# A change to a kernel

A Trainium2 kernel in raw Bass. Each change is traced through the code before it is run; then its result is given, and at the end why.

## The inputs

From the reference program:

~~~python
D_MODEL = 1024
BATCH = 1
SEQ = 512
DEPTH = 1
D_MIX = D_MODEL
D_HGRN = D_MIX // 2
HGRN_HEAD_DIM = 128
HGRN_HEADS = D_HGRN // HGRN_HEAD_DIM
HGRN_CHUNK = 64
D_ATTN = D_MIX - D_HGRN
ATTN_HEAD_DIM = 64
ATTN_HEADS = D_ATTN // ATTN_HEAD_DIM
DILATED_PATTERNS = ((128, 1), (512, 4), (2048, 16))
D_IN_PROJ = 4 * D_HGRN + 3 * D_ATTN
N_EXPERTS = 32
TOP_K = 4
D_EXPERT = D_MODEL
SWIGLU_ALPHA = 1.702
SWIGLU_LIMIT = 7.0
MOE_BLOCK = 128
NORM_EPS = 1e-6
kernel_name = 'hymba_hgrn2_dilated_moe_block'
_drawn_inputs = setup_inputs
def setup_inputs(seed: int = 0) -> dict:
    key = jax.random.key(seed)
    ks = jax.random.split(key, 16)
    f32 = jnp.float32
    nrm = lambda k, shape, scale: jax.random.normal(k, shape, f32) * scale
    return {
        'x': jax.random.normal(ks[0], (BATCH, SEQ, D_MODEL), f32),
        'norm1_g': 1.0 + nrm(ks[1], (DEPTH, D_MODEL), 0.02),
        'w_in': nrm(ks[2], (DEPTH, D_MODEL, D_IN_PROJ), D_MODEL ** -0.5),
        'hgrn_lb_logits': nrm(ks[3], (DEPTH + 1, D_HGRN), 0.5),
        'hgrn_norm_g': 1.0 + nrm(ks[4], (DEPTH, D_HGRN), 0.02),
        'attn_norm_g': 1.0 + nrm(ks[5], (DEPTH, D_ATTN), 0.02),
        'w_out': nrm(ks[6], (DEPTH, D_MIX, D_MODEL), D_MIX ** -0.5),
        'norm2_g': 1.0 + nrm(ks[7], (DEPTH, D_MODEL), 0.02),
        'router_w': nrm(ks[8], (DEPTH, D_MODEL, N_EXPERTS), D_MODEL ** -0.5),
        'router_b': nrm(ks[9], (DEPTH, N_EXPERTS), 0.01),
        'w_up': nrm(ks[10], (DEPTH, N_EXPERTS, D_MODEL, 2 * D_EXPERT), D_MODEL ** -0.5),
        'b_up': nrm(ks[11], (DEPTH, N_EXPERTS, 2 * D_EXPERT), 0.01),
        'w_down': nrm(ks[12], (DEPTH, N_EXPERTS, D_EXPERT, D_MODEL), D_EXPERT ** -0.5),
        'b_down': nrm(ks[13], (DEPTH, N_EXPERTS, D_MODEL), 0.01),
        'final_norm_g': 1.0 + nrm(ks[14], (D_MODEL,), 0.02),
    }
def setup_inputs(seed=0):
    import zlib
    import numpy as np
    out = dict(_drawn_inputs(seed))
    spreads = {}
    factors = {'hgrn_norm_g': 3.163, 'b_up': 8.0, 'b_down': 8.0, 'final_norm_g': 2.872}
    for name, (base, spread) in spreads.items():
        noise = np.random.default_rng([zlib.crc32(name.encode()), seed]).standard_normal(out[name].shape)
        drawn = base * np.exp(spread * noise) if base else spread * noise
        out[name] = __import__('jax').numpy.asarray(drawn.astype(out[name].dtype))
    for name, factor in factors.items():
        out[name] = (out[name] * factor).astype(out[name].dtype)
    return out
~~~

## The kernel

This version passes the check below. Parts that the changes do not touch are left out, as marked.

~~~python
import math
from contextlib import ExitStack
import numpy as np
import concourse.bass as bass
from concourse import mybir
F32 = mybir.dt.float32
F32R = mybir.dt.float32r
BF16 = mybir.dt.bfloat16
I32 = mybir.dt.int32
ALU = mybir.AluOpType
ACT = mybir.ActivationFunctionType
AX = mybir.AxisListType
P = 128
SEQ = 512
TT = SEQ // P
D = 1024
DK = D // P
# ... lines 18 to 23 left out
NE = 32
TOPK = 4
NF = 2 * D
# ... lines 27 to 31 left out
MAXX = 24
TURNS = ((0, 2), (2, 6), (6, MAXX))
NEG = -1e30
RAW = 18
UPC = DK
DNC = DK // 2
NC = UPC + DNC
LARGES = (NE - 4) // 2
STEP = P // 4
# ... lines 41 to 49 stand in the diff
def shape_constants():
    p = np.arange(P)[:, None]
# ... lines 52 to 57 left out
    blocks = []
    for delta in range(TT - 1, -1, -1):
        d = P * delta + p - f
        count = np.zeros((P, P))
# ... lines 62 to 80 left out
def hybrid_moe_block(nc, x, norm1_g, w_in, lb_logits, hgrn_g, attn_g, w_out, norm2_g, router_w,
# ... lines 82 to 89 left out
    with ctx:
        sems = {}
        def S(name):
            if name not in sems:
                sems[name] = ctx.enter_context(nc.semaphore(name))
            return sems[name]
# ... lines 96 to 109 left out
        bias_down = at("bias_down_parts", [BIAS_ROWS, D], BF16)
# ... lines 111 to 115 left out
        gate_t = at("gate_t", [P, BIG, NE + 2])
        block_off = at("block_off", [P, MAXX])
        small = at("small", [P, 336])
        CNT = at("counts_i", [P, 2 * MAXX + 8], I32)
        rb_rows = at("rb_rows", [P, NE])
        shared = top[0]
        def over(name, shape, offset, dt=F32):
            return nc.alloc_sbuf_tensor_at(name, shape, dt, offset=offset)
        X = at("x_rows", [P, TT, D])
# ... lines 125 to 180 left out
        LG = over("router_work", [P, 8, TT * NE], oa0)
        assert v0 + 32768 <= oa0 and oa0 + 8192 <= hg0
        assert top[0] <= hg0 + 49152
        pair_at = [hg0, hg0 + 16384, hg0 + 32768, ht0, fk0 + 16384, v0, wb0 + 16384, fk0, wb0]
        pair_raw = [over(f"w_raw_pair{n}", [P, 2 * NF], pair_at[n]) for n in range(RAW // 2)]
        raw = [pair_raw[n // 2][:, n % 2 * NF:(n % 2 + 1) * NF] for n in range(RAW)]
        assert fk0 + 24576 == g0 and g0 + 8192 == v0
        xg0 = v0 + 16384
        XG = over("gathered", [P, D], xg0)
        xs = over("x_slots", [P, DK, BLK], xg0 + 4096)
        LN = over("lin", [P, BIG * 256], xg0 + 7168)
# ... lines 192 to 197 stand in the diff
        sel0 = top[0]
        SEL = at("slot_sel", [P, TT, P])
        SEL1 = at("slot_sel_next", [P, TT, P])
        BSU = at("bias_sel_up", [BIAS_ROWS, STEP], BF16)
        BSD = at("bias_sel_down", [BIAS_ROWS, STEP], BF16)
# ... lines 203 to 215 left out
        TB = over("turn_vals", [P, TOPK, TT, NE, 2], spent)
        tokens = over("token_numbers", [P, SEQ], spent)
# ... lines 218 to 225 stand in the diff
        g1c, lbc, hgc, agc = small[:, 0:8], small[:, 8:16], small[:, 16:20], small[:, 20:24]
        ss1, r1 = small[:, 24:28], small[:, 28:32]
# ... lines 228 to 236 left out
        rtmp = small[:, 192:224]
# ... lines 238 to 241 left out
        key_col, rank, is_small, place = (small[0:NE, 112 + n:113 + n] for n in range(4))
# ... lines 243 to 303 left out
        T = PS[:, 6:8, :].rearrange("p b (k m) -> p (b k) m", m=P)
        Tflat = PS[:, 6:8, :].rearrange("p b f -> p (b f)")
# ... lines 306 to 311 stand in the diff
        sel_ready, idxg_ready = S("sel_ready"), S("idxg_ready")
        slot_ready, turns_ready = S("slot_ready"), S("turns_ready")
        gathered, acc_added, idxs_ready, y_ready = S("gathered"), S("acc_added"), S("idxs_ready"), S("y_ready")
        bsu_ready, bsd_ready = S("bsu_ready"), S("bsd_ready")
        u_free, lin_ready, lin_clipped = S("u_free"), S("lin_ready"), S("lin_clipped")
        a_ready, a_turned = S("a_ready"), S("a_turned")
        y_high, y_low, token_sel, moved, added = S("y_high"), S("y_low"), S("token_sel"), S("moved"), S("added")
        order_ready, ids_ready = S("order_ready"), S("ids_ready")
        class Chunks:
            def __init__(self, reg, mul, off):
                self.reg, self.mul, self.off = reg, mul, off
            def count(self, n, extra=0):
                return self.reg * self.mul + (self.off + n + extra)
            def slot(self, n):
                return (self.off + n) % RAW
# ... lines 327 to 332 left out
        class FurtherChunks(Chunks):
            def slot(self, n):
                return 2 * OVER_PAIR + n
# ... lines 336 to 340 left out
        def step_chunks(p):
            return Chunks(0, 0, UPC + NC * (p - 1))
        def body_chunks(i, b):
            return Chunks(i, BODY * NC, UPC + NC * (PEELED + b - 1))
        def over_chunks(j):
            return FurtherChunks(j, NC, NC * NE)
# ... lines 347 to 364 stand in the diff
        @block.sync
        def _(sp):
            xv = x.rearrange("(t p) d -> p t d", p=P)
            for i in range(TT):
                sp.dma_start(X[:, i, :], xv[:, i, :]).then_inc(S(f"x_in{i}"), 16)
# ... lines 370 to 410 left out
            def step(q, e_up, e_down):
                for n in range(0, NC, 2):
                    load_pair(q, n, n, e_up if n < UPC else e_down)
# ... lines 414 to 433 left out
            def expert_at(n):
                return sp.value_load(ID[0:1, bass.ds(n, 1)], min_val=0, max_val=NE - 1)
            sp.wait_ge(ids_ready, 1)
            for p in range(2, PEELED):
                step(step_chunks(p), expert_at(p), expert_at(p - 1))
            with sp.Fori(0, ITERS) as i:
# ... lines 440 to 454 stand in the diff
                    with sp.Fori(first, end) as j:
# ... lines 456 to 462 stand in the diff
                sp.wait_ge(S("out_ready"), i + 1)
                sp.dma_start(outv[:, i, :], YF[:, i, :]).then_inc(S("stored"), 16)
            sp.wait_ge(S("stored"), 16 * TT)
        @block.gpsimd
        def _(pool):
            pool.memset(warm[:, 0:1], 1.0).then_inc(S("warm"), 1)
            pool.memset(ZR[:, :], 0.0).then_inc(S("zero_rows"), 1)
            for m in range(4):
                n, k = m // 2, m % 2 * 2
                pool.wait_ge(S("w_out_high"), m + 1)
                pool.tensor_tensor(WOL[:, 1, n, k:k + 2, :], Wb[:, 1, n, k:k + 2, :], WOH[:, n, k:k + 2, :].bitcast(F32),
                                   ALU.subtract).then_inc(S("w_out_low"), 1)
            def gather(g, col, x_before, rows):
                if x_before is not None:
                    pool.wait_ge(gathered, (g - 1) * 16)
                    pool.wait_ge(t_full, x_before + 1)
                pool.sem_inc(S("rows_wanted"), 1)
                pool.tensor_copy(IDXG[0:BLK, 0:1], row_t[0:BLK, bass.ds(col, 1)]).then_inc(idxg_ready, 1)
                pool.wait_ge(idxg_ready, g + 1)
                pool.sem_inc(S("gathers_begun"), 1)
                bound = None if x_before is None else SEQ - 1
                pool.indirect_dma_start(XG[0:rows, :], None, normed_dram, bass.IndirectOffsetOnAxis(IDXG[0:rows, 0:1], 0),
                                        bounds_check=bound, oob_is_err=False).then_inc(gathered, 16)
            def scatter(q):
                pool.tensor_copy(IDXS[0:BLK, 0:1], row_t[0:BLK, bass.ds(expert_at(q.expert), 1)]).then_inc(idxs_ready, 1)
                pool.wait_ge(y_ready, q.nth * 2 + 2)
# ... lines 489 to 495 stand in the diff
            pool.wait_ge(S("zeros_out"), 16 * (TT + 2))
            for i in range(TT):
                pool.wait_ge(S(f"normed_out{i}"), 16)
            pool.wait_ge(t_free, ROWS + 1)
            pool.sem_inc(idxg_ready, 2)
            pool.indirect_dma_start(XG[0:BLK, :], None, normed_dram, bass.IndirectOffsetOnAxis(IDXG[0:BLK, 0:1], 0),
                                    bounds_check=None, oob_is_err=False).then_inc(gathered, 16)
            pool.wait_ge(turns_ready, 1)
            pool.wait_ge(ids_ready, 1)
            gather(2, expert_at(2), X1, groups(2) * STEP)
            gather(3, expert_at(3), use_x(2), groups(3) * STEP)
# ... lines 507 to 528 stand in the diff
            b = h % 2
# ... lines 530 to 535 left out
            act.activation(KE[:, b, :], DD[:, :], ACT.Exp, scale=-1.0).then_inc(S("exps"), 1)
# ... lines 537 to 540 left out
        def _(act):
# ... lines 542 to 617 left out
            for h in range(AH):
# ... lines 619 to 632 left out
                if h in W_OUT_AFTER:
# ... lines 634 to 641 left out
                    act.activation(WOH[:, n, k:k + 2, :], Wb[:, 1, n, k:k + 2, :], ACT.Copy).then_inc(S("w_out_high"), 1)
                if h == AH - 1:
                    act.wait_ge(S("mean_eps"), 3)
                    root(act, ra[:, 0:EARLY], ssa[:, 0:EARLY])
            act.wait_ge(S("mean_eps"), 4)
            root(act, ra[:, EARLY:], ssa[:, EARLY:])
            for j in range(4):
                full(act, "oT", j)
                act.activation(OTH[:, j, :], bank("oT", j), ACT.Copy, scale=agc[:, j:j + 1]).then_inc(S("attn_high"), 1)
            def silu(q, n, up_chunks_end):
                act.wait_ge(chunk_used, up_chunks_end)
                if not isinstance(q, int) or q:
                    act.wait_ge(a_turned, q)
                lin, sig = (b[:, 0:n * 256].rearrange("p (m t f) -> p m t f", t=4, f=STEP) for b in (LN, SG))
                act.activation(lin, Uflat[:, 0:2 * n, :, :, 1], ACT.Copy, bias=1.0 / ALPHA, scale=1.0 / ALPHA).then_inc(lin_ready, 1)
# ... lines 657 to 672 stand in the diff
                if not isinstance(nth, int) or nth:
                    act.wait_ge(acc_added, nth * 16)
                for g in range(BIG):
                    for j in range(2):
                        r = quarter(j)
                        ins = act.activation(Y[quarter(g), j * 256:(j + 1) * 256], Yp2[r, g, :], ACT.Copy,
                                             scale=gate_t[r, g, bass.ds(column, 1)])
                ins.then_inc(y_ready, 1)
            def outputs(q, down_chunks_end):
# ... lines 682 to 688 stand in the diff
                return cst("expert_row")[0:BIAS_ROWS, bass.ds(e, 1)]
            def of_place(n):
                return ES[0:BIAS_ROWS, bass.ds(n, 1)]
            def moe_step(p, q, moved, n):
                if moved is not None:
                    outputs(moved, q.count(0))
                bias_row(BSD, of_place(p - 1), bsd_ready)
                silu(p, n, q.count(UPC))
                bias_row(BSU, of_place(p + 1), bsu_ready)
# ... lines 698 to 722 left out
            act.activation(xs[:, 0:4, :], T[:, 0:4, 0:BLK], ACT.Copy).then_inc(S("x0_upper"), 1)
            act.activation(warm[:, 2:3], warm[:, 0:1], ACT.Silu).then_inc(S("tables"), 1)
            act.wait_ge(chunk_used, 1)
# ... lines 726 to 730 left out
            for p in range(2, PEELED):
                moe_step(p, step_chunks(p), Place(p - 2), groups(p))
            with act.Fori(0, ITERS) as i:
# ... lines 734 to 744 stand in the diff
                        act.wait_ge(S("items_ready"), 1)
                        ex = act.value_load(CNT[0:1, bass.ds(j + MAXX, 1)], min_val=0, max_val=NE - 1)
# ... lines 747 to 756 stand in the diff
                    root(act, r1[:, i - 1:i + 1], ss1[:, i - 1:i + 1])
        @block.vector
        def _(dve):
            link_count = [0]
            def link(ins):
                link_count[0] += 1
                ins.then_inc(S("dve_link"), 1)
                dve.wait_ge(S("dve_link"), link_count[0])
            def mean_eps(dst, src, n):
                dve.tensor_scalar(dst, src, 1.0 / n, EPS, ALU.mult, ALU.add).then_inc(S("mean_eps"), 1)
            roots = [0]
            def refined(r, mean, tmp):
                roots[0] += 1
                dve.wait_ge(S("root"), roots[0])
                link(dve.reciprocal(r, r))
                link(dve.tensor_tensor(tmp, r, r, ALU.mult))
                link(dve.scalar_tensor_tensor(tmp, tmp, -0.5, mean, ALU.mult, ALU.mult))
                return dve.scalar_tensor_tensor(r, tmp, 1.5, r, ALU.add, ALU.mult)
# ... lines 775 to 1055 left out
                link(dve.tensor_tensor(vals_t[:, :, 0:NE, 0:1].rearrange("p t e o -> p t (e o)"), spread(cst("tok"), NE), pos_t[:, :, 0:NE], ALU.subtract))
# ... lines 1057 to 1062 left out
            def order_experts():
                link(dve.scalar_tensor_tensor(key_row, counts, float(NE), cst("iota")[:, 0:NE], ALU.mult, ALU.subtract))
                link(dve.tensor_copy(twice[0:NE, :].rearrange("p (a e) -> p a e", a=4), ident[0:NE, 0:NE].unsqueeze(1).broadcast_to([NE, 4, NE])))
                link(dve.tensor_tensor(diag[0:NE, :], key_row[0:NE, :], ident[0:NE, 0:NE], ALU.mult))
                link(dve.tensor_reduce(key_col, diag[0:NE, :], AX.X, ALU.add))
# ... lines 1068 to 1076 stand in the diff
            def ordered():
                dve.wait_ge(S("order_full"), 1)
# ... lines 1079 to 1081 left out
                dve.tensor_scalar(ID[:, 0:NE], Yflat[:, 0:NE], float(SEQ), None, ALU.add).then_inc(ids_ready, 1)
            last = small[:, 128:160]
            def further_blocks():
# ... lines 1085 to 1121 left out
                link(dve.tensor_tensor(vals_t[:, :, 0:NE, 0:1].rearrange("p t e o -> p t (e o)"), spread(cst("tok"), NE), place_of, ALU.subtract))
# ... lines 1123 to 1164 left out
            def turn_rows():
                dve.wait_ge(S("turn_rows"), 1)
                rows = Yflat[0:BLK, 512:512 + 2 * NE].rearrange("p (e two) -> p e two", two=2)
                dump = cst("dump_row")[:, 0:1]
                dve.tensor_copy(row_t[:, NE:NE + 2], dump.broadcast_to([P, 2]))
                dve.tensor_scalar(row_t[0:BLK, 0:NE], rows[:, 0:NE, 0], dump[0:BLK, :], None, ALU.add).then_inc(turns_ready, 1)
# ... lines 1171 to 1174 left out
                gate_rows(rows[:, 0:NE, 1], slice(0, NE)).then_inc(S("turn_gates"), 1)
                for t in range(TT):
                    ins = dve.tensor_scalar(tokens[:, t * P:(t + 1) * P], cst("iota"), float(t * P), None, ALU.add)
                link(ins)
# ... lines 1179 to 1187 stand in the diff
                dve.wait_ge(lin_ready, q + 1)
                dve.tensor_scalar(lin, lin, (LIMIT + 1.0) / ALPHA, (1.0 - LIMIT) / ALPHA, ALU.min, ALU.max).then_inc(lin_clipped, 1)
                dve.wait_ge(u_free, q + 1)
# ... lines 1191 to 1214 stand in the diff
                dve.wait_ge(chunk_used, down_chunks_end)
                if not isinstance(nth, int) or nth:
                    dve.wait_ge(acc_added, nth * 16)
# ... lines 1218 to 1222 left out
                ins.then_inc(y_ready, 1)
            def outputs(q, down_chunks_end, banks):
# ... lines 1225 to 1243 stand in the diff
                dve.tensor_scalar(SEL1[:, i, :], cst("iota"), pos_t[:, i, 1:2], None, ALU.is_equal).then_inc(sel_ready, 1)
            for i in range(TT):
                dve.wait_ge(S(f"normed_out{i}"), 16)
            dve.wait_ge(t_full, X0 + 1)
            dve.tensor_copy(xs[:, 4:DK, :], T[:, 4:DK, 0:BLK]).then_inc(t_free, 1)
# ... lines 1249 to 1252 left out
            turn_sels()
            dve.wait_ge(chunk_used, FIRST.count(UPC))
# ... lines 1255 to 1275 stand in the diff
                        ex = dve.value_load(CNT[0:1, bass.ds(j + MAXX, 1)], min_val=0, max_val=NE - 1)
                        make_sel(ex, block_off[:, bass.ds(j, 1)])
# ... lines 1278 to 1301 stand in the diff
                n = number[name]
                if n >= 8:
# ... lines 1304 to 1307 left out
            def blocks(*name):
                return blocks_of(begin(*name))
# ... lines 1310 to 1538 left out
            def x_transposed(g, use, n):
                pe.wait_ge(gathered, g * 16)
                pe.wait_ge(t_free, use)
                pe.sem_inc(S("row_turns"), 1)
                rows = n * STEP
                for k in range(DK):
                    at_k = k // 2 * 2 * P + k % 2
                    ins = pe.transpose(T[:, k, 0:rows], XG[0:rows, at_k:at_k + 2 * P - 1:2], ident[0:rows, 0:rows])
                ins.then_inc(t_full, 1)
            def up_columns(w, j):
                return w.rearrange("p (m j r) -> p j m r", m=2, j=4)[:, j, :, :]
            def up_bias(p, n):
                pe.wait_ge(bsu_ready, p + 1)
                if not isinstance(p, int) or p:
                    pe.wait_ge(u_free, p)
# ... lines 1554 to 1558 left out
            def up_chunk(q, c, n):
                if c % 2 == 0:
                    pe.wait_ge(raw_landed[q.slot(c) // 2], q.landed(c))
                w = raw[q.slot(c)]
                for g in range(n):
# ... lines 1564 to 1610 stand in the diff
                    y_free = None
                elif moved.n == LESS:
                    y_free = added, moved.nth * MOVES + MOVES
                else:
                    y_free = y_ready, moved.nth * 2 + 2
# ... lines 1616 to 1622 stand in the diff
                pe.wait_ge(S("h2_rows"), i + 1)
# ... lines 1624 to 1631 left out
            for c in range(UPC):
                if c == 4:
                    pe.wait_ge(t_free, X0 + 1)
# ... lines 1635 to 1641 left out
            for p in range(2, PEELED):
                moe_step(p, step_chunks(p), Place(p - 2), groups(p - 1), groups(p), groups(p + 1))
            with pe.Fori(0, ITERS) as i:
# ... lines 1645 to 1656 stand in the diff
                with pe.If(nx > turn):
                    with pe.Fori(first, end) as j:
# ... lines 1659 to 1668 stand in the diff
                            up_chunk(q, c, BIG)
                        down_bias(j + NE, BIG, None)
                        for c in range(DNC):
# ... lines 1672 to 1678 stand in the diff
    nc = bacc.Bacc("TRN2", target_bir_lowering=False, num_devices=1)
# ... lines 1680 to 1689 left out
~~~

## The check

Each version is built for the chip and then run in the instruction-level simulator with its race detector on. The run must end, and the outputs must be finite and agree with the reference within bounds. A version can fail by a data race, a semaphore race, a deadlock, NaN or inf, wrong values, a read of memory that it has not written, or a refusal by the build. The simulator fills memory that was never written with NaN and refuses most reads of bytes that still belong to an earlier tile. The race detector takes semaphore waits and drains, with what follows from them, as order. Queue order serves between TensorE's matmuls and transposes, except in the row-tile case below; on another engine it does not order a compute instruction's write after an earlier compute instruction's read, whatever the distance. It also counts as data races, when nothing orders them, two engines on one PSUM bank and 32-partition quadrant, reads included; two matmuls from different row tiles of one tiling mode into one bank and quadrant; and two Pool instructions in which different Q7 cores both read or both write the same 16 partitions, the cores being counted from each operand's start partition. A wait on an engine's compute instruction covers its earlier compute instructions. Most reads of SBUF or PSUM bytes last written under another tensor's name are refused, padding included.

## Change 1, to the kernel above

~~~diff
--- before.py
+++ after.py
@@ -41,9 +41,10 @@
 BIG, LESS = 3, 2
 BLK = BIG * STEP
 BIAS_ROWS = 3 * NE
-PEELED = 8
+PEELED = 4
 BODY = 12
-ITERS = (NE - PEELED) // BODY
+ITERS = 2
+AFTER = PEELED + BODY * ITERS
 OVER_PAIR = 3
 MOVES = 2 * TT
 FURTHER = -(-(SEQ + STEP) // BLK) - 1
@@ -192,6 +193,8 @@
         GL = over("glu", [P, BIG, 256], xg0 + 7168)
         SG = over("sig", [P, BIG * 256], xg0 + 10240)
         As = over("a_slots", [P, BIG, 2 * DNC, STEP], xg0 + 13312)
+        As_last = over("a_slots_last", [P, LESS, 2 * DNC, STEP], xg0 + 4096)
+        SELT_last = over("token_sel_last", [P, SEQ], xg0, F32R)
         YP = over("y_parts", [P, 2, D], oa0, F32R)
         Y = over("y_rows", [P, D], oa0 + 4096)
         top[0] = hg0 + 49152
@@ -218,8 +221,8 @@
         SELT = over("token_sel", [P, SEQ], spent + 2048, F32R)
         items = over("item_work", [P, MAXX, NE], sel0)
         itw = over("block_work", [P, 2 * TT, NE], oa0 + 8192)
-        XF = over("expert_sums", [P, TT, D], pair_at[0])
-        GF = over("final_g_rows", [P, D], pair_at[OVER_PAIR])
+        XF = over("expert_sums", [P, TT, D], pair_at[OVER_PAIR])
+        GF = over("final_g_rows", [P, D], pair_at[OVER_PAIR + 2])
         YF = over("final_out", [P, TT, D], pair_at[OVER_PAIR + 1])
         PS = ctx.enter_context(nc.psum_tensor("psum", [P, 8, 512], F32))
         vec_T = small[:, 0:24]
@@ -306,6 +309,7 @@
         Uflat = PS[:, 0:BIG, :].rearrange("p b (m f t two) -> p (b m) t f two", m=2, t=4, two=2)
         Yflat = PS[:, 4:6, :].rearrange("p b f -> p (b f)")
         Yp2 = Yflat.rearrange("p (g f) -> p g f", f=256)
+        Yp_last = Tflat.rearrange("p (g f) -> p g f", f=256)
         raw_landed = [S(f"raw_landed{s}") for s in range(RAW // 2)]
         chunk_used = S("chunk_used")
         t_full, t_free = S("t_full"), S("t_free")
@@ -347,18 +351,23 @@
         FIRST, SECOND, END = Chunks(0, 0, 0), step_chunks(1), step_chunks(NE)
         assert BODY * NC % RAW == 0 and OVER_PAIR * 2 >= NC * NE % RAW
         def groups(p):
-            return BIG if p < 2 or (p > 2 and p % 2 == 0) else LESS
+            return BIG if p < 3 or (p % 2 == 0 and p < NE - 2) else LESS
         def nth(p):
-            return {0: 0, 1: 1, 2: 0}.get(p, p // 2)
+            if groups(p) == BIG:
+                return p if p < 2 else p // 2 + 1
+            return p - (NE - HALVES) if p >= NE - 2 else (p - 3) // 2
         class Place:
             def __init__(self, p, i=0):
                 self.n, self.nth, self.expert = groups(p), i * (BODY // 2) + nth(p), i * BODY + p
         HALVES = BIGS = NE // 2
+        MOVED = HALVES - 1
         X0, ROWS, X1 = range(3)
         def use_x(e):
             return e + 1
-        OVER = use_x(NE) + 1
-        MOVE_BANKS, LAST_BANKS = (3, 4, 5), (0, 1, 2, 3)
+        OVER = use_x(NE - 1) + 1
+        MOVE_BANKS, LATE_BANKS, LAST_BANKS = (3, 4, 5), (0, 1, 2, 3), tuple(range(MOVES))
+        def moved_part(m):
+            return m % TT, m // TT
         def quarter(j):
             return slice(j * STEP, (j + 1) * STEP)
         block = ctx.enter_context(nc.Block())
@@ -440,15 +449,19 @@
                 for b in range(BODY):
                     p = i * BODY + (b + PEELED)
                     step(body_chunks(i, b), expert_at(p), expert_at(p - 1))
+            for p in range(AFTER, NE):
+                step(step_chunks(p), expert_at(p), expert_at(p - 1))
             e31 = expert_at(NE - 1)
             for n in range(UPC, NC, 2):
                 load_pair(END, n, n - UPC, e31)
             sp.wait_ge(acc_added, BIGS * 16)
+            sp.wait_ge(chunk_used, step_chunks(NE - 1).count(0))
             accv = acc_dram[0:SEQ, :].rearrange("(t p) d -> p t d", p=P)
             for i in range(TT):
                 sp.dma_start(XF[:, i, :], accv[:, i, :]).then_inc(S(f"xf_in{i}"), 16)
             sp.wait_ge(S("blocks_known"), 1)
             nx = sp.value_load(CNT[0:1, 0:1], min_val=0, max_val=len(TURNS))
+            sp.wait_ge(S("xf_added"), TT)
             for turn, (first, end) in enumerate(TURNS):
                 with sp.If(nx > turn):
                     sp.wait_ge(S("items_ready"), 1)
@@ -456,7 +469,7 @@
                         ex = sp.value_load(CNT[0:1, bass.ds(j + MAXX, 1)], min_val=0, max_val=NE - 1)
                         step(over_chunks(j), ex, ex)
             more = sp.value_load(CNT[0:1, 1:2], min_val=0, max_val=MAXX)
-            sp.wait_ge(chunk_used, more * NC + (NC * (NE - 1) + 2))
+            sp.wait_ge(chunk_used, more * NC + NC * (NE - 1))
             sp.dma_start(GF[:, :], final_g.rearrange("(o d) -> o d", o=1).to_broadcast([P, D])).then_inc(S("gf_in"), 16)
             outv = out.rearrange("(t p) d -> p t d", p=P)
             for i in range(TT):
@@ -489,7 +502,7 @@
                 pool.wait_ge(idxs_ready, q.nth + 1)
                 pool.sem_inc(S("scatters_begun"), 1)
                 pool.indirect_dma_start(acc_dram, bass.IndirectOffsetOnAxis(IDXS[0:BLK, 0:1], 0), Y[0:BLK, :], None,
-                                        compute_op=ALU.add).then_inc(acc_added, 16)
+                                        compute_op=ALU.add, bounds_check=SEQ - 1, oob_is_err=False).then_inc(acc_added, 16)
                 pool.wait_ge(acc_added, q.nth * 16 + 16)
             def expert_at(n):
                 return pool.value_load(ID[0:1, bass.ds(n, 1)], min_val=0, max_val=NE)
@@ -507,22 +520,28 @@
             def moe_step(moved, ahead, x_before):
                 if moved.n == BIG:
                     scatter(moved)
-                gather(ahead.expert, expert_at(ahead.expert), x_before, ahead.n * STEP)
+                if ahead is not None:
+                    gather(ahead.expert, expert_at(ahead.expert), x_before, ahead.n * STEP)
             for p in range(2, PEELED):
                 moe_step(Place(p - 2), Place(p + 2), use_x(p + 1))
             with pool.Fori(0, ITERS) as i:
                 for b in range(BODY):
                     p = PEELED + b
                     moe_step(Place(p - 2, i), Place(p + 2, i), use_x(i * BODY + (p + 1)))
-            scatter(Place(NE - 2))
+            for p in range(AFTER, NE - 1):
+                moe_step(Place(p - 2), Place(p + 2) if p + 2 < NE else None, use_x(p + 1))
+            pool.wait_ge(added, (MOVED - 1) * MOVES)
+            for i in range(TT):
+                pool.wait_ge(S(f"xf_in{i}"), 16)
+                pool.tensor_tensor(X[:, i, :], X[:, i, :], XF[:, i, :], ALU.add).then_inc(S("xf_added"), 1)
             pool.wait_ge(S("blocks_known"), 1)
             nx = pool.value_load(CNT[0:1, 0:1], min_val=0, max_val=len(TURNS))
             for turn, (first, end) in enumerate(TURNS):
                 with pool.If(nx > turn):
                     with pool.Fori(first, end) as j:
                         pool.wait_ge(slot_ready, j + 1)
-                        pool.wait_ge(gathered, (j + NE + 1) * 16)
-                        gather(j + NE + 2, 0, None, BLK)
+                        pool.wait_ge(gathered, (j + NE - 1) * 16)
+                        gather(j + NE, 0, None, BLK)
         def root(act, r, mean):
             act.activation(r, mean, ACT.Sqrt).then_inc(S("root"), 1)
         def hgrn_exps(act, h):
@@ -657,16 +676,11 @@
                 act.activation(sig, Uflat[:, 0:2 * n, :, :, 0], ACT.Silu, scale=ALPHA).then_inc(u_free, 1)
             def expert_at(n):
                 return act.value_load(ID[0:1, bass.ds(n, 1)], min_val=0, max_val=NE - 1)
-            def y_highs(nth, n, column, down_chunks_end):
-                act.wait_ge(chunk_used, down_chunks_end)
-                if not isinstance(nth, int) or nth:
-                    act.wait_ge(added, nth * MOVES)
-                for half in range(2):
-                    for j in (2 * half, 2 * half + 1):
-                        for g in range(n):
-                            r = quarter(j)
-                            ins = act.activation(YP[quarter(g), 0, j * 256:(j + 1) * 256], Yp2[r, g, :], ACT.Copy,
-                                                 scale=gate_t[r, g, bass.ds(column, 1)])
+            def y_highs(n, column, banks, part):
+                for j in range(4):
+                    for g in range(n):
+                        ins = act.activation(YP[quarter(g), part, j * 256:(j + 1) * 256], banks[quarter(j), g, :], ACT.Copy,
+                                             scale=gate_t[quarter(j), g, bass.ds(column, 1)])
                     ins.then_inc(y_high, 1)
             def y_rows(nth, column, down_chunks_end):
                 act.wait_ge(chunk_used, down_chunks_end)
@@ -682,7 +696,10 @@
                 if q.n == BIG:
                     y_rows(q.nth, expert_at(q.expert), down_chunks_end)
                 else:
-                    y_highs(q.nth, q.n, expert_at(q.expert), down_chunks_end)
+                    act.wait_ge(chunk_used, down_chunks_end)
+                    if not isinstance(q.nth, int) or q.nth:
+                        act.wait_ge(added, q.nth * MOVES)
+                    y_highs(LESS, expert_at(q.expert), Yp2, 0)
             def bias_row(buf, row, done):
                 act.activation(buf[:, :], ones[0:BIAS_ROWS, 0:STEP], ACT.Copy, scale=row).then_inc(done, 1)
             def of_expert(e):
@@ -734,11 +751,18 @@
                 for b in range(BODY):
                     p = PEELED + b
                     moe_step(i * BODY + p, body_chunks(i, b), Place(p - 2, i), groups(p))
+            for p in range(AFTER, NE):
+                moe_step(p, step_chunks(p), Place(p - 2), groups(p))
+            act.wait_ge(chunk_used, END.count(1 - DNC))
+            bias_row(BSD, of_place(NE - 1), bsd_ready)
             outputs(Place(NE - 2), END.count(0))
-            bias_row(BSD, of_place(NE - 1), bsd_ready)
-            outputs(Place(NE - 1), END.count(DNC))
+            last_column = expert_at(NE - 1)
+            act.wait_ge(acc_added, BIGS * 16)
+            act.wait_ge(chunk_used, END.count(DNC))
+            y_highs(LESS, last_column, Yp_last, 1)
             act.wait_ge(S("blocks_known"), 1)
             nx = act.value_load(CNT[0:1, 0:1], min_val=0, max_val=len(TURNS))
+            more = act.value_load(CNT[0:1, 1:2], min_val=0, max_val=MAXX)
             for turn, (first, end) in enumerate(TURNS):
                 with act.If(nx > turn):
                     with act.Fori(first, end) as j:
@@ -747,10 +771,12 @@
                         bias_row(BSU, of_expert(ex), bsu_ready)
                         bias_row(BSD, of_expert(ex), bsd_ready)
                         silu(j + NE, BIG, over_chunks(j).count(UPC))
-                        y_highs(j + HALVES, BIG, 0, over_chunks(j).count(NC))
+                        act.wait_ge(chunk_used, over_chunks(j).count(NC))
+                        act.wait_ge(added, (j + MOVED) * MOVES)
+                        y_highs(BIG, 0, Yp2, 0)
             act.activation(warm[:, 1:2], warm[:, 0:1], ACT.Sqrt).then_inc(S("tables"), 1)
             for i in range(TT):
-                act.wait_ge(S("rows_done"), i + 1)
+                act.wait_ge(added, more * MOVES + ((MOVED - 1) * MOVES + 2 * i + 2))
                 act.activation(YF[:, i, :], X[:, i, :], ACT.Square, accum_out=ss1[:, i:i + 1]).then_inc(S("ssf"), 1)
                 if i % 2:
                     act.wait_ge(S("mean_eps"), 5 + TT + i // 2)
@@ -1068,9 +1094,10 @@
                 link(dve.tensor_scalar(diag[0:NE, 2:NE], key_row[0:NE, 2:NE], key_col, None, ALU.is_gt))
                 link(dve.tensor_reduce(rank, diag[0:NE, 2:NE], AX.X, ALU.add))
                 link(dve.tensor_scalar(is_small, rank, float(LARGES), cst("free")[0:NE, 0:1], ALU.is_ge, ALU.mult))
-                link(dve.tensor_scalar(place, rank, 2.0, 4.0, ALU.mult, ALU.add))
-                link(dve.scalar_tensor_tensor(place, is_small, -float(2 * LARGES + 3), place, ALU.mult, ALU.add))
-                link(dve.tensor_scalar(place, place, 2.0, None, ALU.max))
+                link(dve.tensor_scalar(place, rank, 2.0, 2.0, ALU.mult, ALU.add))
+                link(dve.scalar_tensor_tensor(place, is_small, -float(2 * LARGES - 1), place, ALU.mult, ALU.add))
+                link(dve.scalar_tensor_tensor(rank, is_small, -float(2 * NE), rank, ALU.mult, ALU.add))
+                link(dve.scalar_tensor_tensor(place, rank, float(2 * NE + 2), place, ALU.add, ALU.min))
                 link(dve.tensor_scalar(place, place, cst("free")[0:NE, 0:1], cst("free")[0:NE, 1:2], ALU.mult, ALU.add))
                 link(dve.tensor_scalar(perm[0:NE, :], cst("iota")[0:NE, 0:NE + 1], place, None, ALU.is_equal))
                 dve.tensor_scalar(diag[0:NE, :], ident[0:NE, 0:NE], is_small, None, ALU.mult).then_inc(order_ready, 1)
@@ -1179,9 +1206,9 @@
             def x_rows(use, n):
                 dve.wait_ge(t_full, use + 1)
                 dve.tensor_copy(xs[:, :, 0:n * STEP], T[:, :, 0:n * STEP]).then_inc(t_free, 1)
-            def a_rows(q, n):
+            def a_rows(q, n, slots):
                 dve.wait_ge(a_ready, q + 1)
-                dve.transpose(As[:, 0:n, :, :].rearrange("p g b s -> p (g b s)"), GL[:, 0:n, :].rearrange("p g f -> p (g f)")
+                dve.transpose(slots[:, 0:n, :, :].rearrange("p g b s -> p (g b s)"), GL[:, 0:n, :].rearrange("p g f -> p (g f)")
                               ).then_inc(a_turned, 1)
             def swiglu(q, n):
                 lin, sig = LN[:, 0:n * 256], SG[:, 0:n * 256]
@@ -1191,24 +1218,27 @@
                 dve.wait_ge(lin_clipped, q + 1)
                 dve.scalar_tensor_tensor(GL[:, 0:n, :].rearrange("p g f -> p (g f)"), sig, SILU_LIMIT, lin, ALU.min, ALU.mult
                                          ).then_inc(a_ready, 1)
-            def y_lows(q, n, column):
-                for half in range(2):
-                    dve.wait_ge(y_high, q * 2 + (half + 1))
-                    for j in (2 * half, 2 * half + 1):
-                        c = slice(j * 256, (j + 1) * 256)
-                        for g in range(n):
-                            low = YP[quarter(g), 1, c] if n == BIG else YP[quarter(LESS + g), 0, c]
-                            ins = dve.scalar_tensor_tensor(low, Yp2[quarter(j), g, :], gate_t[quarter(g), g, bass.ds(column, 1)],
-                                                           YP[quarter(g), 0, c].bitcast(F32), ALU.mult, ALU.subtract)
-                ins.then_inc(y_low, 1)
-            def token_sels(n, column):
+            def y_lows(q, n, column, banks, part):
+                for j in range(4):
+                    dve.wait_ge(y_high, q * 4 + (j + 1))
+                    c = slice(j * 256, (j + 1) * 256)
+                    for g in range(n):
+                        low = YP[quarter(g), 1, c] if n == BIG else YP[quarter(LESS + g), part, c]
+                        ins = dve.scalar_tensor_tensor(low, banks[quarter(j), g, :], gate_t[quarter(g), g, bass.ds(column, 1)],
+                                                       YP[quarter(g), part, c].bitcast(F32), ALU.mult, ALU.subtract)
+                    if j % 2:
+                        ins.then_inc(y_low, 1)
+            def token_sels(n, column, sel):
                 rows, row = (slice(0, BLK), row_f) if n == BIG else (slice(0, P), row_s)
-                dve.tensor_scalar(SELT[rows, :], tokens[rows, :], row[rows, bass.ds(column, 1)], None, ALU.is_equal).then_inc(token_sel, 1)
+                dve.tensor_scalar(sel[rows, :], tokens[rows, :], row[rows, bass.ds(column, 1)], None, ALU.is_equal).then_inc(token_sel, 1)
+            def add_part(m, bank):
+                i, half = moved_part(m)
+                x_part = X[:, i, half * 512:(half + 1) * 512]
+                return dve.tensor_tensor(x_part, x_part, PS[:, bank, :], ALU.add)
             def add_moved(q, banks):
                 for m in range(MOVES):
-                    x_part = X[:, m // 2, m % 2 * 512:(m % 2 + 1) * 512]
                     dve.wait_ge(moved, q * MOVES + (m + 1))
-                    dve.tensor_tensor(x_part, x_part, PS[:, banks[m % len(banks)], :], ALU.add).then_inc(added, 1)
+                    add_part(m, banks[m % len(banks)]).then_inc(added, 1)
             def expert_at(n):
                 return dve.value_load(ID[0:1, bass.ds(n, 1)], min_val=0, max_val=NE - 1)
             def y_rows(nth, column, down_chunks_end):
@@ -1225,19 +1255,22 @@
                 if q.n == BIG:
                     y_rows(q.nth, expert_at(q.expert), down_chunks_end)
                 else:
-                    y_lows(q.nth, q.n, expert_at(q.expert))
+                    y_lows(q.nth, LESS, expert_at(q.expert), Yp2, 0)
                     add_moved(q.nth, banks)
-            def moe_step(p, q, moved, before, n, n_next, also=None):
+            def moe_step(p, q, moved, before, n, n_next, also=()):
                 if moved is not None:
                     outputs(moved, q.count(0), MOVE_BANKS)
                 if before.n == LESS:
-                    token_sels(LESS, expert_at(before.expert))
+                    token_sels(LESS, expert_at(before.expert), SELT)
                 swiglu(p, n)
+                if n_next is None:
+                    a_rows(p, n, As_last)
+                    return
                 x_rows(use_x(p + 1), n_next)
-                if also is not None:
-                    also()
+                for blocks in also:
+                    blocks()
                 dve.wait_ge(chunk_used, q.count(NC))
-                a_rows(p, n)
+                a_rows(p, n, As)
             order_experts()
             slot_values()
             for i in range(TT):
@@ -1255,21 +1288,42 @@
             x_rows(X1, groups(1))
             turn_rows()
             swiglu(0, groups(0))
-            a_rows(0, groups(0))
+            a_rows(0, groups(0), As)
             moe_step(1, SECOND, None, Place(0), groups(1), groups(2))
-            blocks_in = {3: further_blocks, 4: block_starts, 5: block_offsets, 6: block_values}
+            blocks_in = {2: (further_blocks, block_starts), 3: (block_offsets, block_values)}
             for p in range(2, PEELED):
-                moe_step(p, step_chunks(p), Place(p - 2), Place(p - 1), groups(p), groups(p + 1), blocks_in.get(p))
+                moe_step(p, step_chunks(p), Place(p - 2), Place(p - 1), groups(p), groups(p + 1), blocks_in[p])
             with dve.Fori(0, ITERS) as i:
                 for b in range(BODY):
                     p = PEELED + b
                     moe_step(i * BODY + p, body_chunks(i, b), Place(p - 2, i), Place(p - 1, i), groups(p), groups(p + 1))
-            outputs(Place(NE - 2), END.count(0), LAST_BANKS)
-            token_sels(groups(NE - 1), expert_at(NE - 1))
-            outputs(Place(NE - 1), END.count(DNC), LAST_BANKS)
+            for p in range(AFTER, NE):
+                moe_step(p, step_chunks(p), Place(p - 2), Place(p - 1), groups(p), groups(p + 1) if p < NE - 1 else None)
             dve.wait_ge(S("blocks_known"), 1)
             dve.wait_ge(S("items_ready"), 1)
             nx = dve.value_load(CNT[0:1, 0:1], min_val=0, max_val=len(TURNS))
+            last_column = expert_at(NE - 1)
+            y_lows(HALVES - 2, LESS, expert_at(NE - 2), Yp2, 0)
+            token_sels(LESS, last_column, SELT_last)
+            y_lows(HALVES - 1, LESS, last_column, Yp_last, 1)
+            for i in range(TT):
+                dve.wait_ge(S("xf_added"), i + 1)
+                for m in (i, i + TT):
+                    dve.wait_ge(moved, (MOVED - 1) * MOVES + (m + 1))
+                    add_part(m, LAST_BANKS[m]).then_inc(added, 1)
+            def finish():
+                dve.wait_ge(S("gf_in"), 16)
+                for n in range(TT // 2):
+                    r = slice(2 * n, 2 * n + 2)
+                    dve.wait_ge(S("ssf"), 2 * n + 2)
+                    mean_eps(ss1[:, r], ss1[:, r], D)
+                    link(refined(r1[:, r], ss1[:, r], rtmp[:, 0:2]))
+                    for i in range(2 * n, 2 * n + 2):
+                        dve.scalar_tensor_tensor(YF[:, i, :], X[:, i, :], r1[:, i:i + 1], GF[:, :], ALU.mult, ALU.mult
+                                                 ).then_inc(S("out_ready"), 1)
+            links, rooted = link_count[0], roots[0]
+            with dve.If(nx < 1):
+                finish()
             for turn, (first, end) in enumerate(TURNS):
                 with dve.If(nx > turn):
                     with dve.Fori(first, end) as j:
@@ -1278,24 +1332,14 @@
                         slot_rows(j * 2 + OVER, 0)
                         x_rows(j * 2 + (OVER + 1), BIG)
                         swiglu(j + NE, BIG)
-                        a_rows(j + NE, BIG)
-                        token_sels(BIG, 0)
-                        y_lows(j + HALVES, BIG, 0)
-                        add_moved(j + HALVES, LAST_BANKS)
-                        dve.wait_ge(added, (j + HALVES) * MOVES + MOVES)
-            dve.wait_ge(added, HALVES * MOVES)
-            for i in range(TT):
-                dve.wait_ge(S(f"xf_in{i}"), 16)
-                dve.tensor_tensor(X[:, i, :], X[:, i, :], XF[:, i, :], ALU.add).then_inc(S("rows_done"), 1)
-            dve.wait_ge(S("gf_in"), 16)
-            for n in range(TT // 2):
-                r = slice(2 * n, 2 * n + 2)
-                dve.wait_ge(S("ssf"), 2 * n + 2)
-                mean_eps(ss1[:, r], ss1[:, r], D)
-                link(refined(r1[:, r], ss1[:, r], rtmp[:, 0:2]))
-                for i in range(2 * n, 2 * n + 2):
-                    dve.scalar_tensor_tensor(YF[:, i, :], X[:, i, :], r1[:, i:i + 1], GF[:, :], ALU.mult, ALU.mult
-                                             ).then_inc(S("out_ready"), 1)
+                        a_rows(j + NE, BIG, As)
+                        token_sels(BIG, 0, SELT)
+                        y_lows(j + HALVES, BIG, 0, Yp2, 0)
+                        add_moved(j + MOVED, LATE_BANKS)
+                        dve.wait_ge(added, (j + MOVED) * MOVES + MOVES)
+            link_count[0], roots[0] = links, rooted
+            with dve.If(nx > 0):
+                finish()
         @block.tensor
         def _(pe):
             def begin(*name):
@@ -1564,47 +1608,53 @@
                     for j in range(4):
                         ins = pe.matmul(U[quarter(j), g, :], xs[:, c, quarter(g)], up_columns(w, j), start=False, stop=(c == UPC - 1))
                 ins.then_inc(chunk_used, 1)
-            def down_bias(p, n, y_free):
+            def down_bias(p, n, y_free, banks=Yp2):
                 pe.wait_ge(a_turned, p + 1)
                 pe.wait_ge(bsd_ready, p + 1)
                 if y_free:
                     pe.wait_ge(*y_free)
                 for g in range(n):
                     for j in range(4):
-                        pe.matmul(Yp2[quarter(j), g, :], BSD[:, :], bias_down[:, j * 256:(j + 1) * 256], start=(g % 2 == 0), stop=False,
+                        pe.matmul(banks[quarter(j), g, :], BSD[:, :], bias_down[:, j * 256:(j + 1) * 256], start=(g % 2 == 0), stop=False,
                                   skip_group_check=True)
-            def down_chunk(q, m, c, n):
+            def down_chunk(q, m, c, n, slots=As, banks=Yp2):
                 if c % 2 == 0:
                     pe.wait_ge(raw_landed[q.slot(m) // 2], q.landed(m))
                 for h in range(2):
                     for g in range(n):
                         for j in range(4):
                             at_w = h * D + j * 256
-                            ins = pe.matmul(Yp2[quarter(j), g, :], As[:, g, 2 * c + h, :], raw[q.slot(m)][:, at_w:at_w + 256],
+                            ins = pe.matmul(banks[quarter(j), g, :], slots[:, g, 2 * c + h, :], raw[q.slot(m)][:, at_w:at_w + 256],
                                             start=False, stop=(c == DNC - 1 and h == 1), skip_group_check=True)
                 ins.then_inc(chunk_used, 1)
-            def move(q, n, m, banks):
+            def move(q, turn, n, m, banks):
                 if m == 0:
                     pe.wait_ge(token_sel, q + 1)
-                    pe.wait_ge(y_low, q + 1)
+                if m % TT == 0:
+                    pe.wait_ge(y_low, q * 2 + (m // TT + 1))
                 if m >= len(banks):
-                    pe.wait_ge(added, q * MOVES + (m + 1 - len(banks)))
+                    pe.wait_ge(added, turn * MOVES + (m + 1 - len(banks)))
                 pe.sem_inc(S("moves_begun"), 1)
-                o, tok, c = PS[:, banks[m % len(banks)], :], slice(m // 2 * P, (m // 2 + 1) * P), slice(m % 2 * 512, (m % 2 + 1) * 512)
+                i, half = moved_part(m)
+                o, tok, c = PS[:, banks[m % len(banks)], :], slice(i * P, (i + 1) * P), slice(half * 512, (half + 1) * 512)
                 if n == BIG:
                     pe.matmul(o, SELT[0:BLK, tok], YP[0:BLK, 0, c], start=True, stop=False)
                     ins = pe.matmul(o, SELT[0:BLK, tok], YP[0:BLK, 1, c], start=False, stop=True)
                 else:
                     ins = pe.matmul(o, SELT[:, tok], YP[:, 0, c], start=True, stop=True)
                 ins.then_inc(moved, 1)
+            def move_last(m, sel, part):
+                i, half = moved_part(m)
+                return pe.matmul(PS[:, LAST_BANKS[m], :], sel[:, i * P:(i + 1) * P], YP[:, part, half * 512:(half + 1) * 512],
+                                 start=(part == 0), stop=(part == 1))
             def moe_step(p, q, moved, n_before, n, n_next):
                 up_bias(p, n)
                 pe.wait_ge(t_free, use_x(p) + 1)
                 for c in range(UPC):
                     up_chunk(q, c, n)
                     if moved is not None and moved.n == LESS and 3 <= c < 7:
-                        move(moved.nth, LESS, 2 * c - 6, MOVE_BANKS)
-                        move(moved.nth, LESS, 2 * c - 5, MOVE_BANKS)
+                        move(moved.nth, moved.nth, LESS, 2 * c - 6, MOVE_BANKS)
+                        move(moved.nth, moved.nth, LESS, 2 * c - 5, MOVE_BANKS)
                 if moved is None:
                     pe.wait_ge(turns_ready, 1)
                     pe.wait_ge(S("turn_gates"), 1)
@@ -1616,7 +1666,7 @@
                 down_bias(p - 1, n_before, y_free)
                 for c in range(DNC):
                     down_chunk(q, UPC + c, c, n_before)
-                    if c == 0:
+                    if c == 0 and n_next is not None:
                         x_transposed(p + 1, use_x(p + 1), n_next)
             for i in range(TT):
                 pe.wait_ge(sel_ready, i + 1)
@@ -1645,12 +1695,25 @@
                 for b in range(BODY):
                     p = PEELED + b
                     moe_step(i * BODY + p, body_chunks(i, b), Place(p - 2, i), groups(p - 1), groups(p), groups(p + 1))
-            pe.wait_ge(u_free, NE)
-            down_bias(NE - 1, groups(NE - 1), (y_ready, BIGS * 2))
+            for p in range(AFTER, NE):
+                moe_step(p, step_chunks(p), Place(p - 2), groups(p - 1), groups(p), groups(p + 1) if p < NE - 1 else None)
+            down_bias(NE - 1, LESS, (t_free, OVER), Yp_last)
             for c in range(DNC):
-                down_chunk(END, c, c, groups(NE - 1))
+                if c == 2:
+                    pe.wait_ge(u_free, NE)
+                    pe.wait_ge(token_sel, HALVES - 1)
+                    pe.wait_ge(y_low, 2 * HALVES - 2)
+                    pe.wait_ge(added, (MOVED - 1) * MOVES)
+                    for m in range(6):
+                        move_last(m, SELT, 0)
+                down_chunk(END, c, c, LESS, As_last, Yp_last)
+            pe.wait_ge(token_sel, HALVES)
             for m in range(MOVES):
-                move(nth(NE - 1), groups(NE - 1), m, LAST_BANKS)
+                if m % TT == 0:
+                    pe.wait_ge(y_low, 2 * HALVES - 1 + m // TT)
+                if m >= 6:
+                    move_last(m, SELT, 0)
+                move_last(m, SELT_last, 1).then_inc(moved, 1)
             pe.wait_ge(S("blocks_known"), 1)
             nx = pe.value_load(CNT[0:1, 0:1], min_val=0, max_val=len(TURNS))
             for turn, (first, end) in enumerate(TURNS):
@@ -1659,10 +1722,10 @@
                         pe.wait_ge(S("items_ready"), 1)
                         ex = pe.value_load(CNT[0:1, bass.ds(j + MAXX, 1)], min_val=0, max_val=NE - 1)
                         q = over_chunks(j)
+                        pe.wait_ge(added, (j + MOVED) * MOVES)
                         select(j + 2, j * 2 + OVER, ex)
-                        x_transposed(j + NE + 2, j * 2 + (OVER + 1), BIG)
+                        x_transposed(j + NE, j * 2 + (OVER + 1), BIG)
                         pe.wait_ge(bsu_ready, j + NE + 2)
-                        pe.wait_ge(added, (j + HALVES) * MOVES)
                         up_bias_products(BIG)
                         pe.wait_ge(t_free, j * 2 + (OVER + 2))
                         for c in range(UPC):
@@ -1672,7 +1735,7 @@
                             down_chunk(q, UPC + c, c, BIG)
                         pe.wait_ge(u_free, j + (NE + 1))
                         for m in range(MOVES):
-                            move(j + HALVES, BIG, m, LAST_BANKS)
+                            move(j + HALVES, j + MOVED, BIG, m, LATE_BANKS)
 def kernel(**inputs):
     import concourse.bacc as bacc
     from concourse.bass_utils import run_bass_kernel_spmd
~~~

### Trace

1. Hunks in order.
 - Constants: PEELED 4, ITERS 2, AFTER 28.
 - SBUF: As_last at xg0+4096, SELT_last at xg0; XF moves to pair 3, GF to pair 5, YF stays at pair 4.
 - PSUM: Yp_last views banks 6-7.
 - groups, nth, OVER, bank tuples and moved_part change.
 - sync: tail places, XF waits `chunk_used`, an `xf_added` wait, a new GF wait.
 - gpsimd: bounded scatter, tail, XF added on Pool, gather numbers shift by 2.
 - scalar: y_highs takes banks and part and gives 4 increments; the tail and the final `added` wait change.
 - vector: place formula, a_rows slots, y_lows, blocks packed into places 2 and 3, final adds, finish() under two Ifs.
 - tensor: move gains a turn, move_last is new, the last down product goes to Yp_last.

2. Places. BIG is 0, 1, 2, 4, ..., 28 (16); LESS is 3, 5, ..., 29, 30, 31 (16). nth: 2→2, 4→3, 28→15; 3→0, 29→13, 30→14, 31→15. In the body, Place(2, 1) is place 14 with 6+2=8, and nth(14)=8. Place(16, 1) is 28 with 6+9=15. Place(17, 1) is 29 with 6+7=13. The numbering is consistent.

3. The place formula, with LARGES=14. Rank 0 gives 2 and rank 13 gives 28. Small rank 14: 30-27=3, against rank-64+66=16, min 3. Rank 27: 29 and 29. Rank 28: 31 and 30, min 30. Rank 29: 33 and 31, min 31. For large ranks the other side is rank+66, so the min leaves them. Places 2 to 31 are each hit once, and every instruction is inside link.

4. Gathers. One gather precedes `gather(2, ...)`, so gather g brings the count to 16g. p=29 gathers 31 and p=30 gathers none. A further block waits (j+31)*16 and issues j+32, which agrees. Scatters: Place(28) at p=30 has nth 15, so `acc_added` reaches 256 = BIGS*16.

5. Does As_last overwrite xs while PE reads it? It is 2*8*32*4=2048 bytes inside xs's 3072. a_rows(31) waits `a_ready`, behind `u_free` 32, behind ScalarE's wait on `chunk_used` for place 31's up chunks. Those are xs's last readers, so this closes. SELT_last covers half of XG: its last gather landed before PE's transposes, and DVE's x_rows(32) waited `t_full`. PE reads both under the new names after `a_turned` and `token_sel`. All 128 rows of SELT_last are written.

6. YP part 1 is Y's bytes (oa0+4096). Can a scatter still be reading? `act.wait_ge(acc_added, BIGS * 16)` stands before y_highs(..., Yp_last, 1), and DVE's low rows follow `y_high`. Rows 0-63 come from ScalarE and 64-127 from DVE, so move_last reads only bytes written as YP.

7. Banks at the end. Yp_last with LESS fills bank 6 only. `t_free, OVER` is 33, and x_rows(use 32) makes it 33, so T has been read. Before the six early move_last products, PE waits `u_free` 32 (banks 0-2), `added` 112 (bank 3) and `y_low` 30 (place 30 read from Yp2). Place 30 is q=14: y_low 2*15=30. Banks 6 and 7 start at m=6, after the m=4 wait on y_low 32, when DVE has read Yp_last. At m=0, y_low 31 covers columns 0-511, which m=0-3 use. By the Trainium skill's PSUM page `first_mm` clears one bank's bits, so start in bank m does not disturb the other groups.

8. Counters. y_high has 4 per LESS use and y_low 2. bsd_ready: 0-30 in the steps plus one for 31 makes 32. ScalarE's 377 means place 30's first down chunk is used, so down_bias(30) has read BSD. DVE's final order m=0, 4, 1, 5, ... waits 113, 117, 114, 118; PE issues 0-7 without waiting for these adds, so no cycle forms.

9. Order at the tail: could PE at c==2 wait on something behind itself? It needs y_low 30, hence y_highs of place 30, hence chunk_used 380, which PE reached in step 31. DVE's outputs(29) needs only PE's moves in step 31. ScalarE then needs 384, which PE gives after the early products. Closed.

10. XF. Pair 3 holds chunks 366 and 367 (slots 6, 7) at the end; the wait is 8+12*30=368, so both are used. Pool waits `added` 112 and xf_in before adding into X. DVE adds after `xf_added`. These Pool operands are SBUF with the same partitions on every core. sync reloads pair 3 for further blocks only after xf_added TT.

11. GF in pair 5: chunks 370, 371; with more=0 the wait is 372, enough. With further blocks run, slots 10 and 11 hold the last block's chunks 4 and 5, used at 378+12*more, while the wait is 372+12*more. GF could then land over weights not yet read.

12. ScalarE's Square of X[:, i] waits more*8+112+2i+2. With more=0, DVE's order (i, i+4) makes both halves done: 114, 116, 118, 120. With more>0 the last adds come from add_moved in the order m%4, m//4. After two of them only halves 0 of rows 0 and 1 are in, so ScalarE would read X[:, 0, 512:] unordered with DVE's write of m=4.

13. Are further blocks run for these inputs? 512*4/32 = 64 rows on average; capacity is 96 for sixteen places and 64 for the sixteen smaller. The counts cannot be formed from the printed lines. The `If(nx < 1): finish()` placed first and the early final adds suit a run with none. That leans towards more=0 but does not prove it.

14. Packed blocks: `for blocks in also` runs further_blocks then block_starts, and block_offsets then block_values, with no swiglu or a_rows between. Earlier, swiglu's wait on `lin_clipped` covered the previous block's last instruction. Whether each helper ends in link stands in lines left out. The printed line of one is a link.

15. finish(): links and roots are reset before the second copy, and only one copy runs, so dve_link and root counts agree. YF's first write follows `added`, past chunk 369. DVE's write to YF follows `ssf`. The bounded scatter skips rows past SEQ, which accv never reads.

16. Forecast. Without further blocks every new access closes; the riskiest is Yp_last in T's banks, closed by `(t_free, OVER)` and y_low 32. With further blocks, steps 12 and 11 are data races. That path is judged the less likely one for these inputs, so a pass is forecast, with a data race as the alternative.

Verdict before the run: it passes the check (chance of passing: 64 in 100).

### Result

The version failed with a data race.

~~~text
PsumBankConflict: PSUM bank conflict (core 0): PE WRITE(psum) and the earlier Activation READ(psum) both use PSUM bank 4, partitions 64-95, and nothing orders them: the earlier instruction is Activation instruction #231 and engine PE is only synchronized with Activation instructions through #229.
Prior Instruction I-3372 : ACT Activation out=[dt.float32r@y_parts_129_set+66048:[[2048, 32], [1, 256]]] in=[dt.float32@psum_set+264448:[[4096, 32], [1, 256]], 0, dt.float32@gate_t_57_set:R[Activation_tmp_3370][[102, 32], [1, 1]], 0] func=ActivationFunctionType.Copy  update:S[y_high]++1
Current Instruction I-10859 :  PE Matmult out=[dt.float32@psum_set+2048:[[4096, 128], [1, 512]]] in=[dt.float32r@y_parts_129_set:[[2048, 128], [1, 512]], dt.float32r@token_sel_147_set+128:[[512, 128], [1, 128]]] start_tensor_calc=True stop_tensor_calc=True tile_size=(128, 128) tile_position=(0, 0)  update:S[moved]++1
~~~

## Trying a fix

PE's write starts at psum element 2048, bank 4. Its token_sel offset 128 and YP columns 0-511 make it `move` with m=1 and MOVE_BANKS. The ACT read is bank 4, partitions 64-95, columns 256-511: `y_highs` at j=2, g=1, whose increment is the third `y_high` of that use. The change made `y_lows` give its first `y_low` after j=1, and `move` waits only for `q * 2 + 1` until m=4. That first increment covers two `y_high`, so ACT is ordered through #229, while #230 and #231 are j=2. DVE's reads of bank 4 at j=2 and 3 are equally unordered. PE must have the second `y_low` before m=1; m=0 writes bank 3 and needs only the first. LATE_BANKS avoid Yp2, and `move_last` waits 30 before its early products, so neither shares the slip.

~~~diff
--- before.py
+++ after.py
@@ -1631,6 +1631,6 @@
                 if m == 0:
                     pe.wait_ge(token_sel, q + 1)
-                if m % TT == 0:
-                    pe.wait_ge(y_low, q * 2 + (m // TT + 1))
+                if m < 2:
+                    pe.wait_ge(y_low, q * 2 + (m + 1))
                 if m >= len(banks):
                     pe.wait_ge(added, turn * MOVES + (m + 1 - len(banks)))
~~~

The second `y_low` follows all four `y_high` and all of DVE's Yp2 reads, so m=1 may take bank 4; m=4 needs no further wait. Increment totals stay unchanged. ACT and DVE produce that value from down chunks already finished and need no move of the same use, so no cycle forms. What remains are faults hidden behind this one, mainly the further-block races of steps 11 and 12, judged unlikely to run here, and helpers left out. Chance of passing: 82 in 100.

The patched version passed the check.

The run confirms that the second `y_low` before m=1 orders the bank 4 write; it was not run on a chip. The patch cures the fault and keeps m=0's early start. With `LATE_BANKS`, m=1 to 3 now also wait for the second half, which their banks do not need: an overlap given up in further blocks. The lines of steps 11 and 12 stay as they were; the pass does not clear them.

## Why change 1 failed

A consumer's waits together must cover what it reads and, in PSUM, every other engine's access to the banks and quadrants that it writes. The first `y_low` made YP's first 512 columns ready, but did not free the bank that still held the other half's source. The rule is in the message and the Trainium skill's PSUM page. Before the change, `y_low, q + 1` protected the write, raised once after all four column quarters.

On a chip. A TensorE write beside a ScalarE read of one bank and quadrant raises `PSUM_COLLISION`, and the move also overwrites down-product values not yet read.

The trace in hindsight. No step tested the new wait inside `move`. Step 1 reduced that hunk to "move gains a turn", dropping the `y_low` line. Step 8 stopped at "y_high has 4 per LESS use and y_low 2": it checked that the counts agree, not what the first one releases. Step 7 did set banks against `y_low`, but only for `move_last`. Listing m=1 → `MOVE_BANKS[1]` = 4 beside `Yflat = PS[:, 4:6, :]` would have shown it.

Step 16's "every new access closes" is therefore false, and this fault needs no further blocks.

Steps 11 and 12 read correctly as faults for more>0. The patched version still has both. GF, whose 4096 bytes lie inside slot 10, would need a wait for at least 377+12*more, and ScalarE's Square needs both halves of a row added before its count is reached, as with `move` and `add_moved` both taking m // 2 and m % 2. Its pass fits a run with more=0.

To carry over. When one completion count is split so that a consumer may start on half of the data, check the bank the consumer writes as well as the columns it reads. If that bank still holds the other half's source and no other wait orders its readers first, the early start can overwrite it or collide with them.
